# A change to a kernel

A Trainium2 kernel in Tile for eight cores. Each change is traced through the code before it is run; then its result is given, and at the end why.

## The reference

~~~python
import jax, jax.numpy as jnp
from jax import lax
import numpy as np
D_MODEL = 1024
BATCH = 1
SEQ = 1024
DEPTH = 2
N_MIXERS = 2
RMS_EPS = 1e-6
LN_EPS = 1e-5
GMLP_EXPAND = 2
GMLP_WIDTH = GMLP_EXPAND * D_MODEL
GMLP_CHUNK = 128
GMLP_GROUPS = 8
GMLP_GROUP_WIDTH = GMLP_WIDTH // GMLP_GROUPS
HEAD_DIM = 64
HEADS_PER_GROUP = D_MODEL // HEAD_DIM
DILATED_GROUPS = ((128, 1), (512, 4), (2048, 16))
N_DIL_GROUPS = len(DILATED_GROUPS)
ATTN_WIDTH = HEADS_PER_GROUP * HEAD_DIM
ATTN_BLOCK = 128
ROPE_THETA = 10000.0
N_A_LAYERS = (DEPTH + 1) // 2
N_B_LAYERS = DEPTH // 2
kernel_name = "hybrid_gmlp_dilated_attn_trunk"
def rms_norm(x, gain):
    xf = x.astype(jnp.float32)
    y = xf * lax.rsqrt(jnp.mean(xf * xf, axis=-1, keepdims=True) + RMS_EPS)
    return (y * gain.astype(jnp.float32)).astype(x.dtype)
def layer_norm(x, gain, bias):
    xf = x.astype(jnp.float32)
    mu = jnp.mean(xf, axis=-1, keepdims=True)
    var = jnp.mean(jnp.square(xf - mu), axis=-1, keepdims=True)
    y = (xf - mu) * lax.rsqrt(var + LN_EPS)
    return (y * gain.astype(jnp.float32) + bias.astype(jnp.float32)).astype(x.dtype)
def rope_tables(seq_len):
    inv_freq = 1.0 / (ROPE_THETA ** (jnp.arange(0, HEAD_DIM, 2, dtype=jnp.float32) / HEAD_DIM))
    ang = jnp.arange(seq_len, dtype=jnp.float32)[:, None] * inv_freq[None, :]
    return jnp.cos(ang), jnp.sin(ang)
def apply_rope(t, cos, sin):
    tf = t.astype(jnp.float32)
    t1, t2 = tf[..., : HEAD_DIM // 2], tf[..., HEAD_DIM // 2:]
    c = cos[None, :, None, :]
    s = sin[None, :, None, :]
    return jnp.concatenate([t1 * c - t2 * s, t2 * c + t1 * s], axis=-1).astype(t.dtype)
def gmlp_mixer(h, w_in, ln_g, ln_b, w_s, b_s, w_out):
    B, S, _ = h.shape
    proj = h @ w_in
    uv = jax.nn.gelu(proj[..., : 2 * GMLP_WIDTH], approximate=False)
    z = proj[..., 2 * GMLP_WIDTH:]
    u, v = uv[..., :GMLP_WIDTH], uv[..., GMLP_WIDTH:]
    v = layer_norm(v, ln_g, ln_b)
    n_chunks = S // GMLP_CHUNK
    vc = v.reshape(B, n_chunks, GMLP_CHUNK, GMLP_GROUPS, GMLP_GROUP_WIDTH)
    causal = jnp.tril(jnp.ones((GMLP_CHUNK, GMLP_CHUNK), dtype=bool))
    w_masked = jnp.where(causal[None], w_s, jnp.zeros_like(w_s))
    sv = jnp.einsum('gts,bnsgc->bntgc', w_masked, vc) + jnp.transpose(b_s)[None, None, :, :, None]
    sv = sv.reshape(B, S, GMLP_WIDTH)
    y = u * sv * jax.nn.silu(z)
    return y @ w_out
def dilated_window_attention(q, k, v, window, dilation):
    B, S, H, Dh = q.shape
    steps = window // dilation
    L = S // dilation
    Lp = ((L + ATTN_BLOCK - 1) // ATTN_BLOCK) * ATTN_BLOCK
    N = Lp // ATTN_BLOCK
    def to_blocks(t):
        t = t.reshape(B, L, dilation, H, Dh).transpose(0, 2, 1, 3, 4)
        t = jnp.pad(t, ((0, 0), (0, 0), (0, Lp - L), (0, 0), (0, 0)))
        return t.reshape(B, dilation, N, ATTN_BLOCK, H, Dh)
    qb, kb, vb = to_blocks(q), to_blocks(k), to_blocks(v)
    pad_prev = ((0, 0), (0, 0), (1, 0), (0, 0), (0, 0), (0, 0))
    kk = jnp.concatenate([jnp.pad(kb, pad_prev)[:, :, :-1], kb], axis=3)
    vv = jnp.concatenate([jnp.pad(vb, pad_prev)[:, :, :-1], vb], axis=3)
    scale = 1.0 / np.sqrt(HEAD_DIM)
    scores = jnp.einsum('brnihk,brnjhk->brnhij', qb.astype(jnp.float32), kk.astype(jnp.float32)) * scale
    i_idx = jnp.arange(ATTN_BLOCK)[:, None]
    j_idx = jnp.arange(2 * ATTN_BLOCK)[None, :]
    n_idx = jnp.arange(N)[:, None, None]
    rel = ATTN_BLOCK + i_idx - j_idx
    valid = (rel >= 0) & (rel <= steps)
    valid = valid[None] & ((n_idx - 1) * ATTN_BLOCK + j_idx[None] >= 0)
    scores = jnp.where(valid[None, None, :, None], scores, -jnp.inf)
    lse = jax.nn.logsumexp(scores, axis=-1)
    p = jnp.exp(scores - lse[..., None])
    o = jnp.einsum('brnhij,brnjhk->brnihk', p.astype(v.dtype), vv)
    o = o.reshape(B, dilation, Lp, H, Dh)[:, :, :L]
    o = o.transpose(0, 2, 1, 3, 4).reshape(B, S, H, Dh)
    lse = lse.transpose(0, 1, 2, 4, 3).reshape(B, dilation, Lp, H)[:, :, :L]
    lse = lse.transpose(0, 2, 1, 3).reshape(B, S, H)
    return o, lse
def dilated_attention_mixer(h, w_in, w_out, cos, sin):
    B, S, _ = h.shape
    proj = h @ w_in
    qkv_width = N_DIL_GROUPS * 3 * ATTN_WIDTH
    qkv = proj[..., :qkv_width].reshape(B, S, N_DIL_GROUPS, 3, HEADS_PER_GROUP, HEAD_DIM)
    z = proj[..., qkv_width:]
    outs, lses = [], []
    for g, (window, dilation) in enumerate(DILATED_GROUPS):
        q = apply_rope(qkv[:, :, g, 0], cos, sin)
        k = apply_rope(qkv[:, :, g, 1], cos, sin)
        o, lse = dilated_window_attention(q, k, qkv[:, :, g, 2], window, dilation)
        outs.append(o)
        lses.append(lse)
    alpha = jax.nn.softmax(jnp.stack(lses, axis=0), axis=0)
    o = jnp.einsum('gbsh,gbshk->bshk', alpha, jnp.stack(outs, axis=0).astype(jnp.float32))
    y = o.astype(h.dtype).reshape(B, S, ATTN_WIDTH) * jax.nn.silu(z)
    return y @ w_out
def setup_float32(seed: int = 0) -> dict:
    key = jax.random.key(0)
    ks = jax.random.split(key, 12)
    D = D_MODEL
    x = jax.random.normal(ks[0], (BATCH, SEQ, D), jnp.float32)
    norm_pre = 1.0 + 0.05 * jax.random.normal(ks[1], (DEPTH, D), jnp.float32)
    norm_post = 1.0 + 0.05 * jax.random.normal(ks[2], (DEPTH, D), jnp.float32)
    a_w_in = jax.random.normal(ks[3], (N_A_LAYERS, D, 3 * GMLP_WIDTH), jnp.float32) * D ** -0.5
    a_ln_g = 1.0 + 0.05 * jax.random.normal(ks[4], (N_A_LAYERS, GMLP_WIDTH), jnp.float32)
    a_ln_b = 0.02 * jax.random.normal(ks[5], (N_A_LAYERS, GMLP_WIDTH), jnp.float32)
    a_w_s = jax.random.normal(ks[6], (N_A_LAYERS, GMLP_GROUPS, GMLP_CHUNK, GMLP_CHUNK), jnp.float32) * GMLP_CHUNK ** -0.5
    a_b_s = 1.0 + 0.1 * jax.random.normal(ks[7], (N_A_LAYERS, GMLP_GROUPS, GMLP_CHUNK), jnp.float32)
    a_w_out = jax.random.normal(ks[8], (N_A_LAYERS, GMLP_WIDTH, D), jnp.float32) * GMLP_WIDTH ** -0.5
    b_w_in = jax.random.normal(ks[9], (N_B_LAYERS, D, N_DIL_GROUPS * 3 * ATTN_WIDTH + ATTN_WIDTH), jnp.float32) * D ** -0.5
    b_w_out = jax.random.normal(ks[10], (N_B_LAYERS, ATTN_WIDTH, D), jnp.float32) * ATTN_WIDTH ** -0.5
    return {"x": x, "norm_pre": norm_pre, "norm_post": norm_post,
            "a_w_in": a_w_in, "a_ln_g": a_ln_g, "a_ln_b": a_ln_b, "a_w_s": a_w_s,
            "a_b_s": a_b_s, "a_w_out": a_w_out, "b_w_in": b_w_in, "b_w_out": b_w_out}
def reference_float32(x, norm_pre, norm_post, a_w_in, a_ln_g, a_ln_b, a_w_s, a_b_s, a_w_out, b_w_in, b_w_out):
    cos, sin = rope_tables(x.shape[1])
    for i in range(DEPTH):
        h = rms_norm(x, norm_pre[i])
        j = i // N_MIXERS
        if i % N_MIXERS == 0:
            y = gmlp_mixer(h, a_w_in[j], a_ln_g[j], a_ln_b[j], a_w_s[j], a_b_s[j], a_w_out[j])
        else:
            y = dilated_attention_mixer(h, b_w_in[j], b_w_out[j], cos, sin)
        x = x + rms_norm(y, norm_post[i])
    return x
_drawn_inputs = setup_float32
def setup_float32(seed=0):
    import zlib
    import numpy as np
    out = dict(_drawn_inputs(seed))
    spreads = {}
    factors = {'a_ln_b': 5.168}
    for name, (base, spread) in spreads.items():
        noise = np.random.default_rng([zlib.crc32(name.encode()), seed]).standard_normal(out[name].shape)
        drawn = base * np.exp(spread * noise) if base else spread * noise
        out[name] = __import__('jax').numpy.asarray(drawn.astype(out[name].dtype))
    for name, factor in factors.items():
        out[name] = (out[name] * factor).astype(out[name].dtype)
    return out
def setup_inputs():
    return {k: jnp.asarray(v).astype(jnp.bfloat16) for k, v in setup_float32(0).items()}
def reference(**inputs):
    out = reference_float32(**{k: v.astype(jnp.float32) for k, v in inputs.items()})
    return jax.tree.map(lambda v: v.astype(jnp.bfloat16), out)
~~~

## The kernel

This version passes the check below. Parts that the changes do not touch are left out, as marked.

~~~python
import numpy as np
import ml_dtypes
import concourse.bass as bass
from concourse import mybir
from concourse.replica_groups import get_cc_xor_peer_info
BF = mybir.dt.bfloat16
F32 = mybir.dt.float32
I32 = mybir.dt.int32
AF = mybir.ActivationFunctionType
OP = mybir.AluOpType
GROUPS = [list(range(8))]
D = 1024
S = 1024
BIG = 1e30
NEGINF = -3e38
LANES = 3
def input_shard_spec():
    m = ("core_a", "core_b", "hbm")
    return {
        "a_ln_g": (None, m),
        "a_ln_b": (None, m),
        "a_w_s": (None, m, None, None),
        "a_b_s": (None, m, None),
    }
def _tables():
# ... lines 26 to 28 left out
    cos = np.tile(np.cos(ang).T, (4, 1))
    sin = np.tile(np.sin(ang).T, (4, 1))
# ... lines 31 to 36 left out
    j = np.arange(128)[None, :]
    add = lambda ok: np.where(ok, 0.0, -BIG)
    cur, prev = j <= i, j >= i
    res = i % 4 == j % 4
    m01 = np.concatenate([add(prev), add(cur)], 1)
    m2 = np.concatenate([add(res), add(res & cur)], 1)
    big = np.concatenate([cos, sin, m01, m2], 1).astype(bf)
    to_dil = (np.arange(32)[None, :] == i // 4).astype(np.float32)
# ... lines 45 to 49 left out
def kernel(tc, ins, outs):
# ... lines 51 to 53 left out
    PE, ACT, DVE, POOL, SP = nc.tensor, nc.scalar, nc.vector, nc.gpsimd, nc.sync
# ... lines 55 to 59 left out
    with tc.sbuf_pool(name="per", bufs=1) as per, tc.sbuf_pool(name="rot2", bufs=2) as r2, tc.psum_pool(name="ps", bufs=1) as psp:
        def bank(shape=(128, 512), dt=F32, tag="ps", nm="bk"):
            return psp.tile(list(shape), dt, name=nm, tag=tag, bufs=6 if tag == "ps" else 2)
        idt = per.tile([128, 128], BF, name="idt")
        small = per.tile([128, small_np.shape[1]], BF, name="small")
        big = per.tile([128, big_np.shape[1]], BF, name="big")
        ptab = per.tile([128, pair_np.shape[1]], F32, name="ptab")
# ... lines 67 to 70 left out
        wout = per.tile([128, 16, D], BF, name="wout")
        bw = per.tile([128, 8, 10, 128], BF, name="bw")
        bwo = per.tile([128, 8, D], BF, name="bwo")
        mhalf = per.tile([128, 8], F32, name="mhalf")
        POOL.memset(mhalf[:], -0.5)
        ones = per.tile([128, 128], BF, name="ones")
        POOL.memset(ones[:], 1.0)
        POOL.affine_select(idt[:], ones[:], [[-1, 128]], OP.is_equal, 0.0, base=0, channel_multiplier=1)
        wide = per.tile([128, 512], BF, name="wide")
        POOL.memset(wide[:], 0.0)
        gP = per.tile([128, 512], BF, name="gP")
        gQ = per.tile([128, 512], BF, name="gQ")
        gF = per.tile([128, 512], BF, name="gF")
        gF4 = per.tile([128, 256], BF, name="gF4")
        x1q = [per.tile([128, 256], F32, name=f"x1q{q}") for q in range(2)]
        xo = [per.tile([128, 512], BF, name=f"xo{h}") for h in range(2)]
        xq = [per.tile([128, 512], BF, name=f"xq{h}") for h in range(2)]
        x1 = [per.tile([128, 512], F32, name=f"x1{h}") for h in range(2)]
        s4 = [per.tile([128, 4], F32, name=f"s4{h}") for h in range(2)]
        h2T = [per.tile([128, 8, 8, 64], BF, name="h2T0"), per.tile([128, 8, 2, 8, 32], BF, name="h2T1")]
        st = per.tile([128, 8, 6], F32, name="st")
        stall = [per.tile([128, 8, 4, 6], F32, name=f"stall{h}") for h in range(2)]
        yR = [per.tile([128, 8, 2, 64], BF, name=f"yR{h}") for h in range(2)]
        h2s = [per.tile([128, 2, 4, 64], BF, name=f"h2s{h}") for h in range(2)]
        def rsqrt(pool, a, n, nm):
            y = pool.tile([128, n], F32, name="rq" + nm)
            POOL.tensor_tensor(y[:], a[:], mhalf[:, 0:n], OP.pow)
            return y
        class Exchange:
            def __init__(self, *dsts, pieces=None):
                self.dst = dsts[0]
                self.cm = tc.collective(replica_groups=GROUPS, shared_outs=list(dsts), sems=pieces or len(dsts))
                self.cc = self.cm.__enter__()
            def send(self, d_ap, s_ap, **kw):
                inc = self.cc.remote_dma_broadcast_einops(d_ap, s_ap, remote_sem=self.cc.sems[0], **kw)
                self.cc.wait_inc(self.cc.sems[0], inc, acquire=[self.dst])
                self.cm.__exit__(None, None, None)
            def send_one(self, i, dst, d_ap, s_ap, **kw):
                inc = self.cc.remote_dma_broadcast_einops(d_ap, s_ap, remote_sem=self.cc.sems[i], **kw)
                self.cc.wait_inc(self.cc.sems[i], inc, acquire=[dst])
            def send_pieces(self, d_aps, s_aps, **kw):
                incs = [self.cc.remote_dma_broadcast_einops(d, s, remote_sem=sem, **kw) for d, s, sem in zip(d_aps, s_aps, self.cc.sems)]
                for d, inc, sem in zip(d_aps, incs, self.cc.sems):
                    self.cc.wait_inc(sem, inc, acquire=[d])
                self.cm.__exit__(None, None, None)
# ... lines 116 to 121 left out
        xn = pa.tile([128, 4, D], BF, name="xn")
        xs = pa.tile([64, D], BF, name="xs")
        hs = pa.tile([128, 8, 64], BF, name="hs")
        hT1 = pa.tile([128, 8, 8, 64], BF, name="hT1")
        yA = [pa.tile([128, 8, 2, 64], BF, name=f"yA{h}") for h in range(2)]
        wv = pa.tile([128, 8, 256], BF, name="wv")
        wu = pa.tile([128, 8, 256], BF, name="wu")
        wz = pa.tile([128, 8, 256], BF, name="wz")
        g0 = pa.tile([128, 8], BF, name="g0")
        g0f = pa.tile([128, 8], F32, name="g0f")
        win = ins["a_w_in"]
        loads = []
        def load(dst, src):
            return SP.dma_start(dst, src)
        def big_load(dst, src):
            i = load(dst, src)
            if len(loads) >= LANES:
                tc.add_manual_dep(i.ins, loads[-LANES].ins.name, mybir.DependencyInfo(mybir.DependencyClass.Sync, mybir.DependencyReason.DATA), reason="few loads in flight")
            loads.append(i)
        def loadx(c):
            load(xn[:, c, :], x[0, c * 128:(c + 1) * 128, :])
        def loadw(t, off, k0=0, k1=8):
            load(t[:, k0:k1], win[0, k0 * 128:k1 * 128, bass.ds(pid * 256 + off, 256)].rearrange("(k p) n -> p k n", p=128))
        wsn = pa.tile([128, 128], BF, name="wsn")
        lng = pa.tile([128, 2], BF, name="lng")
        lnb = pa.tile([128, 2], BF, name="lnb")
        bsB = pa.tile([128, 128], BF, name="bsB")
        def halves(n):
            return slice(n * 64, n * 64 + 64), slice(n * 512, n * 512 + 512)
        smalls = []
        smalls.append(lambda: load(ptab[:], paird[:, :]))
        for n in range(2):
            ps_, cs = halves(n)
            smalls.append(lambda ps_=ps_, cs=cs: load(xo[0][ps_, :], x[0, bass.ds(pid * 64, 64), cs]))
            smalls.append(lambda ps_=ps_, cs=cs: load(gQ[ps_, :], ins["norm_pre"][1:2, cs].partition_broadcast(64)))
            smalls.append(lambda ps_=ps_, cs=cs: load(gP[ps_, :], ins["norm_post"][0:1, cs].partition_broadcast(64)))
        for n in range(2):
            ps_, cs = halves(n)
            for q in range(2):
                smalls.append(lambda n=n, q=q, cs=cs: load(xo[1][n * 64 + q * 32:n * 64 + q * 32 + 32, :], x[0, bass.ds(pid * 32 + 512 + 256 * q, 32), cs]))
            smalls.append(lambda ps_=ps_, cs=cs: load(gF[ps_, :], ins["norm_post"][1:2, cs].partition_broadcast(64)))
        with nc.allow_non_contiguous_dma(reason="small per-channel vectors"):
            loadx(0)
# ... lines 165 to 184 left out
        JS = [0, 1, 3, 4, 6, 7, 2, 5, 8, 9]
# ... lines 186 to 202 left out
        hT0 = pa.tile([128, 8, 512], BF, name="hT0")
        def hT(h, k):
            return hT0[:, k, :] if h == 0 else hT1[:, k].rearrange("p r t -> p (r t)")
        vsb = pa.tile([128, 8, 256], BF, name="vsb")
        vh = pa.tile([128, 8, 256], BF, name="vh")
        def fold(t, ks, eng):
            for k in ks:
                if eng is ACT:
                    ACT.activation(t[:, k, :], t[:, k, :], AF.Copy, scale=g0f[:, k:k + 1])
                else:
                    DVE.tensor_scalar(t[:, k, :], t[:, k, :], g0f[:, k:k + 1], None, OP.mult)
        rs_of = {}
        def sq_x(c, eng):
            junk = pa2.tile([128, D], BF, name="junk")
            ss = pa2.tile([128, 1], F32, name="ss", bufs=4)
            rs = pa2.tile([128, 1], F32, name="rs", bufs=4)
            if eng is ACT:
                ACT.activation(junk[:], xn[:, c, :], AF.Square, accum_out=ss[:])
            else:
                sb = pa2.tile([128, 1], F32, name="sb")
                ACT.activation(junk[:, 0:512], xn[:, c, 0:512], AF.Square, accum_out=ss[:])
                DVE.scalar_tensor_tensor(junk[:, 512:1024], xn[:, c, 512:1024], 1.0, xn[:, c, 512:1024], OP.mult, OP.mult, accum_out=sb[:])
            POOL.tensor_scalar(rs[:], ss[:], 1e-6 * D, sb[:] if eng is None else 0.0, OP.add, OP.add)
            POOL.tensor_tensor(rs[:], rs[:], mhalf[:, 0:1], OP.pow)
            rs_of[c] = rs
        tps = {}
        def scale_x(c):
            DVE.tensor_scalar(xn[:, c, :], xn[:, c, :], rs_of[c][:], float(D) ** 0.5, OP.mult, OP.mult)
        def tr_x(c):
            tps[c] = bank((128, 8, 128), BF, nm="tp")
            for k in range(8):
                PE.transpose(tps[c][:, k, :], xn[:, c, k * 128:(k + 1) * 128], ident)
        def evac_x(c, eng):
            (DVE.tensor_copy if eng is DVE else ACT.copy)(hT0[:, :, c * 128:(c + 1) * 128], tps[c][:])
        def own_rs():
            junk = pa2.tile([128, D], BF, name="junk")
            ss = pa2.tile([64, 1], F32, name="sso")
            rs = pa2.tile([64, 1], F32, name="rso")
            ACT.activation(junk[0:64, :], xs[:], AF.Square, accum_out=ss[:])
            POOL.tensor_scalar(rs[:], ss[:], 1e-6 * D, None, OP.add)
            POOL.tensor_tensor(rs[:], rs[:], mhalf[0:64, 0:1], OP.pow)
            return rs
        def own_scale(rs):
            DVE.tensor_scalar(xs[:], xs[:], rs[:], float(D) ** 0.5, OP.mult, OP.mult)
        def own_tr():
            tp = bank((128, 8, 64), BF, nm="tpo")
            for k in range(8):
                PE.transpose(tp[:, k, :], xs[:, k * 128:(k + 1) * 128], ident[0:64, 0:64])
            DVE.tensor_copy(hs[:], tp[:])
        def vpart(c):
            vp = bank((128, 256))
            for k in range(8):
                PE.matmul(vp[:], hT(c // 4, k)[:, c % 4 * 128:c % 4 * 128 + 128], wv[:, k, :], start=(k == 0), stop=(k == 7))
            ACT.activation(vsb[:, c, :], vp[:], AF.Gelu)
        def bn(c):
            DVE.bn_stats(st[:, c, :], vsb[:, c, :])
        def stats_send(ex, h):
            (ex.send if h else lambda d, s, **kw: ex.send_one(0, stall[0][:], d, s, **kw))(stall[h][:].rearrange("p r c s -> p r (c s)"), st[:, 4 * h:4 * h + 4, :].rearrange("p c s -> p (c s)"), repeat="R p f -> S p R f")
        def proj_A(w, h, ct, mid=()):
            p = bank()
            for k in range(8):
                if k == 4:
                    for f in mid:
                        f()
                PE.matmul(p[:], w[:, k, ct * 128:(ct + 1) * 128], hT(h, k), start=(k == 0), stop=(k == 7))
            return p
        def zpart(h, ct, later=None):
            zp = proj_A(wz, h, ct)
            zt = pa2.tile([128, 512], BF, name="zt")
            ACT.activation(zt[:], zp[:], AF.Tanh, scale=0.5)
            zz = pa2.tile([128, 512], BF, name=f"zz{ct}")
            f = lambda: DVE.scalar_tensor_tensor(zz[:], zt[:], 1.0, zp[:], OP.add, OP.mult)
            f() if later is None else later.append(f)
            return zz
        vn = {}
        def vnorm_stats(h):
            mv = pa2.tile([128, 4, 2], F32, name="mv")
            for c in range(4):
                DVE.bn_aggr(mv[:, c, :], stall[h][:, :, c, :])
            ve = pa2.tile([128, 4], F32, name="ve")
            DVE.tensor_scalar(ve[:], mv[:, :, 1], 1e-5, None, OP.add)
            vn[h] = mv, rsqrt(pa2, ve, 4, "v")
        def vnorm(h):
            mv, rsv = vn[h]
            nmr = pa2.tile([128, 4], F32, name="nmr")
            def one(c):
                DVE.tensor_scalar(vh[:, 4 * h + c, :], vsb[:, 4 * h + c, :], rsv[:, c:c + 1], nmr[:, c:c + 1], OP.mult, OP.add)
            return [lambda: DVE.scalar_tensor_tensor(nmr[:], mv[:, :, 0], -1.0, rsv[:], OP.mult, OP.mult)] + [lambda c=c: one(c) for c in range(4)]
        def spatial(h, ct, zz):
            sp = bank((128, 4, 128), tag="oz", nm="sp")
            for c in range(4):
                PE.matmul(sp[:, c, :], vh[:, 4 * h + c, ct * 128:(ct + 1) * 128], wsT[:], start=True, stop=True)
            sv = pa2.tile([128, 4, 128], BF, name="sv")
            DVE.scalar_tensor_tensor(sv[:], sp[:], hg[:, ct:ct + 1], t2[:, ct:ct + 1, :].to_broadcast([128, 4, 128]), OP.mult, OP.add)
            svz = pa2.tile([128, 512], BF, name=f"svz{ct}")
            DVE.tensor_tensor(svz[:], sv[:].rearrange("p c t -> p (c t)"), zz[:], OP.mult)
            return svz
        ugs = {}
        def upart(h, ct, svz, mid=()):
            up = proj_A(wu, h, ct, mid)
            ug = pa2.tile([128, 512], BF, name="ug")
            ACT.activation(ug[:], up[:], AF.Gelu)
            ugs[h, ct] = ug
            if svz is not None:
                umul(h, ct, svz)
        def umul(h, ct, svz):
            ug = ugs[h, ct]
            if h == 0:
                DVE.tensor_tensor(yA[h][:, :, ct, :], ug[:].rearrange("p (s t) -> p s t", s=8), svz[:].rearrange("p (s t) -> p s t", s=8), OP.mult)
            else:
                a, b = (t[:].rearrange("p (q s t) -> p s q t", q=2, s=8) for t in (ug, svz))
                DVE.tensor_tensor(yA[h][:, :, ct, :].rearrange("p s (q t) -> p s q t", q=2), a, b, OP.mult)
        def out_proj(h, mid=()):
            y2 = bank(tag="oz", nm="y2")
            for kk in range(16):
                if kk == 5:
                    for f in mid:
                        f()
                for n in range(2):
                    PE.matmul(y2[n * 64:n * 64 + 64, :], yR[h][:, kk // 2, kk % 2, :], wout[:, kk, n * 512:(n + 1) * 512], start=(kk == 0), stop=(kk == 15))
            return y2
        sums = []
        def mid_norm(h, mid=(), fill=()):
            y2 = out_proj(h, mid)
            s3 = s4[h]
            yp = r2.tile([128, 512], BF, name="yp")
            DVE.tensor_tensor(yp[:], y2[:], gP[:], OP.mult)
            junkb = r2.tile([128, 512], BF, name="junk5")
            ACT.activation(junkb[:], yp[:], AF.Square, accum_out=s3[:, 2:3])
            junk = r2.tile([128, 512], BF, name="junk5")
            ACT.activation(junk[:], y2[:], AF.Square, accum_out=s3[:, 0:1])
            junkc = r2.tile([128, 512], BF, name="junk6")
            DVE.scalar_tensor_tensor(junkc[:], yp[:], 2.0, xo[h][:], OP.mult, OP.mult, accum_out=s3[:, 1:2])
            if h == 1:
                ex_h2[1] = Exchange(h2T[1][:], pieces=2)
            yield
            pp = bank((128, 4), tag="oz", nm="pp")
            PE.matmul(pp[:], pair, s3[:], start=True, stop=True)
            c3 = r2.tile([128, 4], F32, name="c3")
            a = r2.tile([128, 1], F32, name="a0")
            DVE.tensor_scalar(a[:], pp[:, 0:1], 1.0 / D, 1e-6, OP.mult, OP.add)
            DVE.tensor_scalar(c3[:], pp[:], 1.0 / D, None, OP.mult)
            sx = r2.tile([128, 1], F32, name="sx")
            DVE.tensor_scalar(sx[:], pp[:, 3:4], 1.0 / D, 1e-6, OP.mult, OP.add)
            rs = rsqrt(r2, a, 1, "m")
            yq = r2.tile([128, 512], BF, name="yq")
# ... lines 349 to 351 left out
            t = r2.tile([128, 1], F32, name="tm")
            DVE.tensor_scalar(t[:], c3[:, 2:3], rs[:], c3[:, 1:2], OP.mult, OP.add)
            v = r2.tile([128, 1], F32, name="vm")
            DVE.tensor_scalar(v[:], t[:], rs[:], sx[:], OP.mult, OP.add)
            rs2 = rsqrt(r2, v, 1, "n")
            for _ in range(2):
                fill and fill.pop(0)()
            r12 = r2.tile([128, 1], F32, name="r12")
            DVE.tensor_tensor(r12[:], rs[:], rs2[:], OP.mult)
            d1 = r2.tile([128, 128], BF, name="d1")
            d2 = r2.tile([128, 128], BF, name="d2")
            DVE.tensor_scalar(d2[:], ident, rs2[:], None, OP.mult)
            DVE.tensor_scalar(d1[:], ident, r12[:], None, OP.mult)
            while sums:
                sums.pop(0)()
            yield
            tph = bank((128, 4, 2, 64), tag="oz", nm="tph")
            for dj in range(4):
                PE.matmul(tph[:, dj, :, :].rearrange("p n t -> p (n t)"), xq[h][:, dj * 128:dj * 128 + 128], d2[:], start=True, stop=False)
                PE.matmul(tph[:, dj, :, :].rearrange("p n t -> p (n t)"), yq[:, dj * 128:dj * 128 + 128], d1[:], start=False, stop=True)
            ACT.copy(h2s[h][:].rearrange("p n d t -> p d n t"), tph[:])
            if h == 0:
# ... lines 374 to 376 left out
            while fill:
                fill.pop(0)()
            DVE.scalar_tensor_tensor(x1[h][:], yp[:], rs[:], xo[h][:], OP.mult, OP.add)
            if h == 1:
                for q in range(2):
                    for c in range(4):
                        r0 = c // 2 * 64 + q * 32
                        SP.dma_start(x1q[q][c * 32:c * 32 + 32, :], x1[1][r0:r0 + 32, c % 2 * 256:c % 2 * 256 + 256])
            yield
        def a2a(ex, h):
            ex.send(yR[h][:].rearrange("p r c t -> p r (c t)"), yA[h][:].rearrange("p r c t -> p r (c t)"), rearrange="R P S F -> S P R F")
        ex_h2 = {}
        wsm = pa.tile([128, 128], BF, name="wsm")
        wsT = pa.tile([128, 128], BF, name="wsT")
        hbs = pa.tile([128, 128], F32, name="hbs")
        hg = pa.tile([128, 2], F32, name="hg")
        hb = pa.tile([128, 2], F32, name="hb")
        t2 = pa.tile([128, 2, 128], F32, name="t2")
        def spatial_weight():
            wsTp = bank((128, 128), BF, nm="wsTp")
            PE.transpose(wsTp[:], wsm[:], ident)
            DVE.tensor_copy(wsT[:], wsTp[:])
            DVE.tensor_scalar(hbs[:], bsB[:], 0.5, None, OP.mult)
            DVE.tensor_scalar(hg[:], lng[:], 0.5, None, OP.mult)
            DVE.tensor_scalar(hb[:], lnb[:], 0.5, None, OP.mult)
        def spatial_bias():
            rsp = bank((128, 128))
            PE.matmul(rsp[:], ones[:], wsT[:], start=True, stop=True)
            for ct in range(2):
                DVE.scalar_tensor_tensor(t2[:, ct, :], rsp[:], hb[:, ct:ct + 1], hbs[:], OP.mult, OP.add)
        def own_tokens(h):
            DVE.tensor_tensor(xq[h][:], xo[h][:], gQ[:], OP.mult)
            junk = r2.tile([128, 512], BF, name="junk5")
            ACT.activation(junk[:], xo[h][:], AF.Square, accum_out=s4[h][:, 3:4])
        warm = pa.tile([128, 1], F32, name="warm")
# ... lines 412 to 414 left out
        for _ in range(8):
# ... lines 416 to 465 left out
        zf0.pop(0)()
        svs.append(spatial(0, 1, zz1))
        umul(0, 0, svs[0])
        upart(0, 1, svs[1])
# ... lines 470 to 488 left out
        z11 = zpart(1, 1, zf)
        fill.append(zf[1])
        upart(1, 0, None, [lambda: next(m0)])
        svs = [spatial(1, 0, z10), spatial(1, 1, z11)]
        umul(1, 0, svs[0])
# ... lines 494 to 498 left out
        with tc.sbuf_pool(name="pb", bufs=1, reuse_waits="tile") as pb, tc.sbuf_pool(name="pb2", bufs=2, reuse_waits="tile") as pb2:
            qk = {(g, w): pb.tile([128, S], BF, name=f"qk{g}{w}") for g in range(3) for w in range(2)}
            V0 = pb.tile([128, 8, 128], BF, name="V0")
            V12 = pb.tile([128, 8, 2, 128], BF, name="V12")
            zzb = [pb.tile([128, 512], BF, name=f"zzb{h}") for h in range(2)]
            yB = [pb.tile([128, 512], BF, name=f"yB{h}") for h in range(2)]
            yR2 = pb.tile([128, 8, 64], BF, name="yRb")
            yRq = pb.tile([128, 2, 8, 32], BF, name="yRq")
            xf = wout[:, 0:4, :].rearrange("p a (b f) -> p (a b) f", b=2)
            xfq = wout[:, 4:8, :].rearrange("p a (b f) -> p (a b) f", b=4).rearrange("p (q r) f -> p q r f", q=2)
            def hk(h, k):
                return h2T[h][:, k].rearrange("p r t -> p (r t)") if h == 0 else h2T[h][:, k].rearrange("p q r t -> p (q r t)")
            def perm(ap):
                return ap.rearrange("p (i r) -> p r i", r=4)
            roped = {}
            def P(hf, g, w, *mid):
# ... lines 515 to 520 left out
                raw = pb2.tile([128, 512], BF, name="raw")
# ... lines 522 to 524 left out
                ra = pb2.tile([128, 512], BF, name="ra")
                rb = pb2.tile([128, 512], BF, name="rb")
# ... lines 527 to 533 left out
            def R(hf, g, w, defer=False):
                ra, rb = roped[hf, g, w]
                rp = bank()
                PE.matmul(rp[:], rot, rb[:], start=True, stop=True)
                def add():
                    if g == 0:
                        DVE.tensor_tensor(qk[g, w][:, hf * 512:hf * 512 + 512], rp[:], ra[:], OP.add)
                    else:
                        dv = qk[g, w][:].rearrange("p (r n i) -> p r n i", r=4, n=2)[:, :, hf, :]
                        DVE.tensor_tensor(dv, perm(rp[:]), perm(ra[:]), OP.add)
                sums.append(add) if defer else add()
            def qblocks(hf, g):
                if g == 0:
                    return [(b - 4 * hf, b, b > 0) for b in range(4 * hf, 4 * hf + 4)]
                return [(r, 2 * r + hf, hf == 1) for r in range(4)]
            def scores(hf, g, e, mx, zs, split):
# ... lines 550 to 559 left out
                nm = pb2.tile([128, 2, 2], F32, name="nm", bufs=3)
                def maxima(i):
                    li, qb, hp = blks[i]
                    nn = 256 if hp else 128
                    for h in range(2):
                        sc[h, li] = pb2.tile([128, 256], F32, name="sc", bufs=8)
                        DVE.tensor_tensor_reduce(sc[h, li][:, 0:nn], tl[h][:, i * 256:i * 256 + nn], mk[:, 256 - nn:256], 1.0, NEGINF, OP.add, OP.max, accum_out=mx[:, h * 4 + li:h * 4 + li + 1])
                def negate(i, n):
                    DVE.tensor_scalar(nm[:, :, i:i + n], mx.rearrange("p (h b) -> p h b", h=2)[:, :, e + i:e + i + n], -0.125, None, OP.mult)
                def rest():
                    maxima(1)
                    negate(1, 1)
                maxima(0)
                if split:
                    negate(0, 1)
                    rests.append(rest)
                else:
                    if hf == 1:
# ... lines 578 to 580 left out
                def one(h, li, nn):
                    pt = pb2.tile([128, 256], BF, name="pt", bufs=26) if nn == 256 else pb2.tile([128, 128], BF, name="ps", bufs=18)
                    ACT.activation(pt[:, 0:nn], sc[h, li][:, 0:nn], AF.Exp, bias=nm[:, h, li - e:li - e + 1], scale=0.125, accum_out=zs[:, h * 4 + li:h * 4 + li + 1])
                    pts[hf, g, h, li] = pt
                for li, qb, hp in blks:
                    for h in range(2):
                        pend.append(lambda h=h, li=li, nn=256 if hp else 128: one(h, li, nn))
            pend = []
            rests = []
            def exps(n=4):
                while pend and n:
                    pend.pop(0)()
                    n -= 1
            pts = {}
            def to_dilated(S0, MZ):
                ex_ = pb2.tile([128, 4, 4, 4], F32, name="exd")
                DVE.tensor_tensor(ex_[:], S0[:].rearrange("p (c b) -> p b c", b=4).unsqueeze(3).to_broadcast([128, 4, 4, 4]),
                                  is_res.unsqueeze(1).unsqueeze(1).to_broadcast([128, 4, 4, 4]), OP.mult)
                def move():
                    bm = bank((128, 16), nm="bm")
                    for b in range(4):
                        PE.matmul(bm[32 * b:32 * b + 32, :], to_dil, ex_[:, b, :, :].rearrange("p c r -> p (c r)"), start=True, stop=True, tile_position=(0, 32 * b))
                    DVE.tensor_copy(MZ[:, :, 0, :], bm[:].rearrange("p (s x) -> p s x", s=2))
                return move
            def weights(MZ, n=2):
                M = pb2.tile([128, 8], F32, name="Mj")
                DVE.tensor_reduce(M[:], MZ[:, 0, :, :].rearrange("p g x -> p x g"), mybir.AxisListType.X, OP.max)
                d = pb2.tile([128, 3, 8], F32, name="dj")
                DVE.tensor_tensor(d[:], MZ[:, 0, :, :], M[:].unsqueeze(1).to_broadcast([128, 3, 8]), OP.subtract)
                e = pb2.tile([128, 3, 8], F32, name="ej")
                exps(n)
                ACT.activation(e[:], d[:], AF.Exp, scale=0.125)
                exps()
                yield
                w = pb2.tile([128, 3, 8], F32, name="wj")
                DVE.tensor_tensor(w[:], e[:], MZ[:, 1, :, :], OP.mult)
                zt = pb2.tile([128, 8], F32, name="zj")
                DVE.tensor_reduce(zt[:], w[:].rearrange("p g x -> p x g"), mybir.AxisListType.X, OP.add)
                DVE.reciprocal(zt[:], zt[:])
                a = pb2.tile([128, 3, 8], F32, name="aj")
                DVE.scalar_tensor_tensor(a[:], e[:], 0.5, zt[:].unsqueeze(1).to_broadcast([128, 3, 8]), OP.mult, OP.mult)
                yield a
            def to_tokens(a):
                ex_ = pb2.tile([128, 4, 4, 2], BF, name="ext")
                DVE.tensor_tensor(ex_[:], a[:, 0, :].rearrange("p (h r) -> p r h", h=2).unsqueeze(2).to_broadcast([128, 4, 4, 2]),
                                  is_blk.unsqueeze(1).unsqueeze(3).to_broadcast([128, 4, 4, 2]), OP.mult)
                def move():
                    bm = bank((128, 8), nm="bm")
                    for r in range(4):
                        PE.matmul(bm[:], to_tok[:, 3 - r:131 - r], ex_[:, r, :, :].rearrange("p b h -> p (b h)"), start=(r == 0), stop=(r == 3))
                    a0 = pb2.tile([128, 4, 2], F32, name="a0t")
                    DVE.tensor_copy(a0[:].rearrange("p b h -> p (b h)"), bm[:])
                    return a0
                return move
            def diagonals(hf, g, ag, engs=(DVE,), lis=range(4)):
                dg = {}
                for li in lis:
                    for h in range(2):
                        dg[li, h] = pb2.tile([128, 128], BF, name="dg", bufs=24)
                        eng = engs[(li * 2 + h) % len(engs)]
                        if eng is ACT:
                            ACT.activation(dg[li, h][:], ident, AF.Copy, scale=ag(h, li))
                        else:
                            eng.tensor_scalar(dg[li, h][:], ident, ag(h, li), None, OP.mult)
                return dg
            def weighted_banks(hf, g, dg, q=None):
                units = [(li, qb, kb, 128 * (hp and kb == qb)) for li, qb, hp in qblocks(hf, g) for kb in ((qb - 1, qb) if hp else (qb,)) if q is None or g or li // 2 == q]
                nu, cs = (2, slice(0, 128)) if q is None or g == 0 else (4, slice(q * 64, q * 64 + 64))
                for u0 in range(0, len(units), nu):
                    us = units[u0:u0 + nu]
                    tp = bank((128, nu, 2, 256 // nu), nm="tw")
                    for u, (li, qb, kb, off) in enumerate(us):
                        for h in range(2):
                            PE.matmul(tp[:, u, h, :], pts[hf, g, h, li][:, off:off + 128], dg[li, h][:, cs], start=True, stop=True, skip_group_check=True)
                    n = len(us)
                    pw = pb2.tile([128, 512], BF, name="pw", bufs=12)
                    pw = pw[:].rearrange("p (u h n) -> p u h n", u=nu, h=2)
                    turn[0] += 1
                    (ACT.copy if turn[0] % 3 else DVE.tensor_copy)(pw[:, 0:n], tp[:, 0:n])
                    yield g, pw, us
            turn = [0]
            def add_values(O, bk, started, q=None):
                g, pw, us = bk
                for u, (li, qb, kb, off) in enumerate(us):
                    for h in range(2):
# ... lines 666 to 674 left out
                        PE.matmul(dst, lv, p, start=h not in started, stop=True, skip_group_check=True)
                        started.add(h)
            def v0proj(hf, *mid):
                vp = bank((128, 512))
                for b in range(4):
                    if b == 3 - hf:
                        for f in mid:
                            f()
                    for k in range(8):
                        PE.matmul(vp[:, b * 128:b * 128 + 128], hk(hf, k)[:, b * 128:b * 128 + 128], bw[:, k, 6, :], start=(k == 0 and b == 0), stop=(k == 7), skip_group_check=True)
                return lambda eng: eng(V0[:, 4 * hf:4 * hf + 4, :].rearrange("p b n -> p (b n)"), vp[:])
            def v12proj(hf, r0, *mid):
                vp = bank((128, 2, 256))
                for e in range(2):
                    if e:
                        for f in mid:
                            f()
                    for k in range(8):
                        PE.matmul(vp[:, e, :], hk(hf, k)[:, r0 + e::4], bw[:, k, 7:9, :].rearrange("p j n -> p (j n)"), start=(k == 0 and e == 0), stop=(k == 7), skip_group_check=True)
                vdst = V12[:].rearrange("p (r n) g k -> p r n (g k)", n=2)[:, r0:r0 + 2, hf, :]
                return lambda eng: eng(vdst, vp[:])
            def zproj(hf):
                p = bank(nm="zb")
                for k in range(8):
                    PE.matmul(p[:], bw[:, k, 9, :], hk(hf, k), start=(k == 0), stop=(k == 7))
                zt = pb2.tile([128, 512], BF, name="ztb", bufs=1)
                yield
                ACT.activation(zt[:], p[:], AF.Tanh, scale=0.5)
                yield
                DVE.scalar_tensor_tensor(zzb[hf][:], zt[:], 1.0, p[:], OP.add, OP.mult)
                yield
            def gather0(cc, q, src):
                for arm in tc.SwitchCoreId([mybir.EngineType.Pool], n=128):
                    r = arm.logical % 8
                    to = get_cc_xor_peer_info(arm.logical, r)
                    cc.remote_dma(xfq[:, q, r, :], src[:], remote_sem=cc.sems[2 + q], pid=to.peer_pid, routing_id=to.peer_routing_id, dma_engine_mask=to.peer_dma_mask)
                    if r == 0:
                        inc = sum(get_cc_xor_peer_info(arm.logical + p, p).peer_dma_mask.bit_count() for p in range(8))
                        cc.wait_inc(cc.sems[2 + q], inc, acquire=[xfq[:, q]])
                ov = out[0].rearrange("(h r t) f -> h t r f", h=4, t=32)
                for c in range(4):
                    (SP, ACT)[c % 2 * q].dma_start(ov[2 + q][:, :, c * 256:c * 256 + 256], xfq[c * 32:c * 32 + 32, q])
            none = lambda: None
            def finish_quarter(q):
                o2 = bank((128, 256), tag="oz", nm="o2q")
                for k in range(8):
                    for c in range(4):
                        PE.matmul(o2[c * 32:c * 32 + 32, :], yRq[:, q, k, :], bwo[:, k, c * 256:c * 256 + 256], start=(k == 0), stop=(k == 7), tile_position=(0, 32 * c))
                yield
                ss = pb2.tile([128, 1], F32, name="ssq")
                junk = pb2.tile([128, 256], BF, name="junkq", bufs=1)
                ACT.activation(junk[:], o2[:], AF.Square, accum_out=ss[:])
                og = pb2.tile([128, 256], F32, name="ogq")
                DVE.tensor_tensor(og[:], o2[:], gF4[:], OP.mult)
                yield
                pp = bank((128, 4), nm="ppq")
                PE.matmul(pp[:, 0:1], quad, ss[:], start=True, stop=True)
                a = pb2.tile([128, 1], F32, name="aq")
                DVE.tensor_scalar(a[:], pp[:, 0:1], 1.0 / D, 1e-6, OP.mult, OP.add)
                rs = rsqrt(pb2, a, 1, "q")
                yield
                x2 = pb2.tile([128, 256], BF, name="x2q")
                DVE.scalar_tensor_tensor(x2[:], og[:], rs[:], x1q[q][:], OP.mult, OP.add)
                yield x2
            def finish(hf, mid=(), fill=()):
                o2 = bank(tag="oz", nm="o2")
                for k in range(8):
                    if k == 6:
                        for f in mid:
                            f()
                    for n in range(2):
                        PE.matmul(o2[n * 64:n * 64 + 64, :], yR2[:, k, :], bwo[:, k, n * 512:(n + 1) * 512], start=(k == 0), stop=(k == 7))
                ss = pb2.tile([128, 1], F32, name="ssb")
                junk = pb2.tile([128, 512], BF, name="junkb", bufs=1)
                ACT.activation(junk[:], o2[:], AF.Square, accum_out=ss[:])
                ex = Exchange(xf)
                yield
                pp = bank((128, 4), tag="oz", nm="ppb")
                PE.matmul(pp[:, 0:1], pair, ss[:], start=True, stop=True)
                a = pb2.tile([128, 1], F32, name="ab")
                DVE.tensor_scalar(a[:], pp[:, 0:1], 1.0 / D, 1e-6, OP.mult, OP.add)
                og = pb2.tile([128, 512], F32, name="og", bufs=1)
                DVE.tensor_tensor(og[:], o2[:], gF[:], OP.mult)
                rs = rsqrt(pb2, a, 1, "b")
                for f in fill:
                    f()
                yield
                x2 = pb2.tile([128, 512], BF, name="x2", bufs=1)
                POOL.tensor_scalar(og[:], og[:], rs[:], None, OP.mult)
                POOL.tensor_tensor(x2[:], og[:], x1[hf][:], OP.add)
                ex.send(xf, x2[:], repeat="R p f -> S p R f")
                ov = out[0].rearrange("(h r t) f -> h t r f", h=2, t=64)
                for n in range(2):
                    SP.dma_start(ov[0][:, :, n * 512:(n + 1) * 512], xf[n * 64:n * 64 + 64, :, :])
                yield
            def front(hf, t1, t2, t3, t4):
                S0 = pb2.tile([128, 16], F32, name="S0")
                MZ = pb2.tile([128, 2, 3, 8], F32, name="MZ")
                def Sc(g, e, split=False):
                    mx, zs = (S0[:, 0:8], S0[:, 8:16]) if g == 0 else (MZ[:, 0, g, :], MZ[:, 1, g, :])
                    return lambda: scores(hf, g, e, mx, zs, split)
                def Ro(g, w, defer=False):
                    return lambda: R(hf, g, w, defer)
                moves = []
                def dil():
                    moves.append(to_dilated(S0, MZ))
                def undil():
                    moves[0]()
                P(hf, 0, 0)
                t1()
                P(hf, 0, 1, Ro(0, 0))
                t2()
                P(hf, 1, 0, Ro(0, 1))
                t3()
                P(hf, 1, 1, Ro(1, 0), Sc(0, 0, True))
                t4()
                if hf == 0:
                    side = mid_norm(1, [exps, Ro(1, 1), Sc(0, 2)], [Sc(1, 2), lambda: None, lambda: P(hf, 2, 1, Ro(2, 0, True))])
                    next(side)
                    P(hf, 2, 0, Sc(1, 0, True))
                    next(side)
                    v0proj(hf, Ro(2, 1), dil)(ACT.copy)
                    exps()
                    next(side)
                    v12proj(hf, 0, Sc(2, 0))(DVE.tensor_copy)
                    Sc(2, 2)()
                    exps()
                    undil()
                    w = weights(MZ)
                    next(w)
                else:
                    P(hf, 2, 0, Ro(1, 1), Sc(0, 2, True))
                    P(hf, 2, 1, Ro(2, 0), Sc(1, 0, True))
                    side = finish(0, [exps, Ro(2, 1), Sc(1, 2), dil])
                    next(side)
                    exps()
                    v0proj(hf, lambda: next(side), Sc(2, 0))(ACT.copy)
                    exps()
                    next(side)
                    v12 = v12proj(hf, 0, Sc(2, 2), undil)
                    w = weights(MZ, 4)
                    next(w)
                    v12(DVE.tensor_copy)
                z = zproj(hf)
                next(z)
                next(z)
                def ag(g):
                    return lambda h, li: a[:, g, h * 4 + li:h * 4 + li + 1]
                if hf == 0:
                    v12 = v12proj(hf, 2)
                    a = next(w)
                    move0 = to_tokens(a)
                    d1 = diagonals(hf, 1, ag(1))
                    d2 = diagonals(hf, 2, ag(2), (POOL,) * 6 + (DVE,) * 2)
                    return move0, d1, d2, [lambda: v12(ACT.copy), lambda: next(z)]
                a = next(w)
                move0 = to_tokens(a)
                d1 = diagonals(hf, 1, ag(1), lis=(0, 1))
                a0 = []
                v12 = v12proj(hf, 2, lambda: a0.append(move0()))
                d1.update(diagonals(hf, 1, ag(1), lis=(2, 3)))
                d2 = diagonals(hf, 2, ag(2), (POOL, ACT) * 3 + (DVE,) * 2)
                return a0[0], d1, d2, lambda: v12(ACT.copy), lambda: next(z)
            def tail(hf, move0, d1, d2, late):
                O = bank(tag="oz", nm="O")
                started = set()
                bks = []
                def run(g, dg):
                    for bk in weighted_banks(hf, g, dg):
                        bks.append(bk)
                        if len(bks) > 3 and len(bks) % 2 == 0:
                            for b in bks[-4:-2]:
                                add_values(O, b, started)
                        yield
                turn[0] = 0
                yield from run(1, d1)
                for f in late:
                    f()
                a0 = move0()
                d0 = diagonals(hf, 0, lambda h, li: a0[:, li, h:h + 1])
                yield from run(2, d2)
                yield from run(0, d0)
                ex = Exchange(yR2[:])
                for bk in bks[-2:]:
                    add_values(O, bk, started)
                DVE.tensor_tensor(yB[hf][:], O[:], zzb[hf][:], OP.mult)
                ex.send(yR2[:], yB[hf][:].rearrange("p (s t) -> p s t", s=8), rearrange="R P S F -> S P R F")
            def tail_quarters(a0, d1, d2, copy_v12, gate):
                def diag0(*lis):
                    return diagonals(1, 0, lambda h, li: a0[:, li, h:h + 1], (DVE, POOL), lis)
                d0 = diag0(0, 1)
                copy_v12()
                ex = Exchange(yRq[:], xfq, pieces=4)
                cc = ex.cc
                O, started, bks = {}, {}, []
                def add(i):
                    q, bk = bks[i]
                    if q not in O:
                        O[q], started[q] = bank(tag="oz", nm="Oq"), set()
                    add_values(O[q], bk, started[q], q)
                    if i % 6 == 5:
                        c = slice(q * 256, q * 256 + 256)
                        DVE.tensor_tensor(yB[1][:, c], O[q][:, 0:256], zzb[1][:, c], OP.mult)
                        inc = cc.remote_dma_broadcast_einops(yRq[:, q], yB[1][:, c].rearrange("p (s t) -> p s t", s=8), remote_sem=cc.sems[q], rearrange="R P S F -> S P R F")
                        cc.wait_inc(cc.sems[q], inc, acquire=[yRq[:, q]])
                turn[0] = 0
                for q in range(2):
                    for g, dg in ((1, d1), (2, d2), (0, d0)):
                        for bk in weighted_banks(1, g, dg, q):
                            bks.append((q, bk))
                            if len(bks) == 3:
                                gate()
                                d0.update(diag0(2, 3))
                            if len(bks) > 3:
                                add(len(bks) - 4)
                for i in range(9, 12):
                    add(i)
                ms = ms_cm
                for q in range(2):
                    f = finish_quarter(q)
                    next(f)
                    if q == 0:
                        scratch = bank(nm="scratch")
                        for _ in range(2):
                            PE.matmul(scratch[:], ones[:], wide[:], start=True, stop=True)
                    next(f)
                    next(f)
                    x2 = next(f)
                    ms.__exit__(None, None, None)
                    gather0(cc, q, x2)
                    if q == 0:
                        ms = tc.manual_schedule(engines={mybir.EngineType.PE, mybir.EngineType.Activation, mybir.EngineType.DVE, mybir.EngineType.Pool})
                        ms.__enter__()
                ex.cm.__exit__(None, None, None)
            tl0 = tail(0, *front(0, none, lambda: own_tokens(1), none, none))
            def some(n):
                return lambda: [next(tl0, None) for _ in range(n)]
            tail_quarters(*front(1, some(3), some(3), some(3), some(4)))
~~~

## The check

Each version is built for the chip and then run in the instruction-level simulator with its race detector on. The run must end, and the outputs must be finite and agree with the reference within bounds. A version can fail by a data race, a semaphore race, a deadlock, NaN or inf, wrong values, a read of memory that it has not written, or a refusal by the build. The simulator fills memory that was never written with NaN and refuses most reads of bytes that still belong to an earlier tile. Tile gives a tile its slot at its first write; tiles of one tag take their slots in the order in which the code first writes them, while other ready work may be reordered; a deadlock over slots is found when the kernel is built.

## Change 1, to the kernel above

~~~diff
--- before.py
+++ after.py
@@ -829,10 +829,9 @@
                     return move0, d1, d2, [lambda: v12(ACT.copy), lambda: next(z)]
                 a = next(w)
                 move0 = to_tokens(a)
-                d1 = diagonals(hf, 1, ag(1), lis=(0, 1))
-                a0 = []
-                v12 = v12proj(hf, 2, lambda: a0.append(move0()))
-                d1.update(diagonals(hf, 1, ag(1), lis=(2, 3)))
+                d1 = diagonals(hf, 1, ag(1))
+                v12 = v12proj(hf, 2)
+                a0 = [move0()]
                 d2 = diagonals(hf, 2, ag(2), (POOL, ACT) * 3 + (DVE,) * 2)
                 return a0[0], d1, d2, lambda: v12(ACT.copy), lambda: next(z)
             def tail(hf, move0, d1, d2, late):
@@ -878,17 +877,23 @@
                         inc = cc.remote_dma_broadcast_einops(yRq[:, q], yB[1][:, c].rearrange("p (s t) -> p s t", s=8), remote_sem=cc.sems[q], rearrange="R P S F -> S P R F")
                         cc.wait_inc(cc.sems[q], inc, acquire=[yRq[:, q]])
                 turn[0] = 0
-                for q in range(2):
-                    for g, dg in ((1, d1), (2, d2), (0, d0)):
-                        for bk in weighted_banks(1, g, dg, q):
-                            bks.append((q, bk))
-                            if len(bks) == 3:
-                                gate()
-                                d0.update(diag0(2, 3))
-                            if len(bks) > 3:
-                                add(len(bks) - 4)
-                for i in range(9, 12):
-                    add(i)
+                gens = [(q, gen) for q in range(2) for gen in [(bk for g, dg in ((1, d1), (2, d2), (0, d0)) for bk in weighted_banks(1, g, dg, q))]]
+                def transposes(q):
+                    for _, bk in zip(range(3), gens[q][1]):
+                        bks.append((q, bk))
+                def adds(i):
+                    for j in range(i, i + 3):
+                        add(j)
+                transposes(0)
+                gate()
+                d0.update(diag0(2, 3))
+                transposes(0)
+                adds(0)
+                transposes(1)
+                adds(3)
+                transposes(1)
+                adds(6)
+                adds(9)
                 ms = ms_cm
                 for q in range(2):
                     f = finish_quarter(q)
~~~

### Trace

**Step 1. Hunks in order.**
- Front, hf == 1: `d1` is built by one `diagonals(hf, 1, ag(1))` over all four `li` (tag "dg", bufs 24). `v12proj(hf, 2)` loses its mid callback, so `move0()` (tag "ps" bank "bm", tile "a0t") is emitted after both `e` halves.
- `tail_quarters`: the nested loops become `gens`, a list of two (q, generator) pairs, consumed in threes by `transposes(q)`. `add` runs in threes through `adds`. Touched: tags "ps" (tw), "pw" (12), "oz" (O), "dg", and the semaphores `cc.sems[0..1]` through `add`.

**Step 2. Front hunk: is the order of "dg" tiles or the data changed?** `diagonals` loops `for li in lis: for h in range(2)`, so one call over `range(4)` writes the same eight tiles in the same order as calls over (0, 1) and (2, 3). The engine tuple is `(DVE,)` either way. Totals for hf 1 are 8 for d1, 8 for d2, 4 for `diag0(0, 1)` and 4 for `diag0(2, 3)`, 24 in all. The 24 of hf 0 are last read in `tail(0)`. That generator has 2 + 2 + 4 yields, since hf 0 gives 4, 4 and 7 units at `nu` = 2. The `some` calls make 13 `next` calls, so its emission ends before these writes. No slot wait turns back on itself.

**Step 3. `move0` moved: who writes `a0` before its first read?** `a0 = [move0()]` is executed before `return a0[0], ...`. `move` does four PE matmuls into "bm", then `DVE.tensor_copy(a0...)`. `diag0(0, 1)` reads it later in `tail_quarters`. The tile is written under that name first. The vp bank is no longer open around a foreign bank, and its group starts with `start=(k == 0 and e == 0)` in its own bank. This closes.

**Step 4. "ps" slots (6).** When the tail begins, "zb" waits for `gate` and vp for `copy_v12()`, which is emitted first. Each "tw" bank is evacuated by the copy into `pw` before its `yield`. `gate()` comes after three transposes. At most zb, vp, bm and three tw banks are in question, and every release is emitted before, or does not depend on, later tw writes. The order of bank first writes up to the gate is tw, tw, tw. This closes.

**Step 5. `zip(range(3), gens[q][1])`: is an item lost between calls?** `zip` asks `range` first. At exhaustion `range` stops it before the generator is advanced. So three banks are taken per call. Bank counts for hf 1: g 1 has four `li` with hp true, 8 units, `nu` = 4, two banks. g 2 gives two. g 0 with a `q` has two `li`, 4 units, `nu` = 2, two banks. Six per generator, taken as 3 + 3. `bks` reaches 12 and `adds(0), (3), (6), (9)` cover indices 0 to 11 after they are appended: 6 entries at `adds(0)`, 9 at `adds(3)`, 12 at `adds(6)`. The index bound holds.

**Step 6. `d0` keys: can a lookup fail?** The tuple `((1, d1), (2, d2), (0, d0))` is the outermost iterable of the generator expression, so it is evaluated at creation, holding the dict object. `d0.update(diag0(2, 3))` mutates that dict before the second `transposes(0)`, which is where g 0 begins (bank 4). All eight keys exist whatever `li` is asked for. This closes without a KeyError.

**Step 7. Which `q` does each generator pass to `weighted_banks`?** The expression is `weighted_banks(1, g, dg, q)` inside a generator expression inside a list comprehension whose own loop is `for q in range(2)`. Only the outermost iterable, the tuple, is evaluated at creation. The inner iterable `weighted_banks(1, g, dg, q)` is evaluated when the generator runs, once per `g`. There `q` is a free name, bound to the comprehension's cell, shared by both generators.

By hand: the comprehension runs q = 0, makes generator A; q = 1, makes generator B; it ends with the cell at 1. No generator has been advanced yet. `transposes(0)` then advances A, which calls `weighted_banks(1, 1, d1, 1)`, not with 0. The parameter `q` of `transposes` is a different name and does not enter A. The pair's own stored `q` is never used, only `gens[q][1]`. The later `for q in range(2)` of `tail_quarters` is another scope's name and does not rewrite the cell.

**Step 8. Effect on the numbers.** In `weighted_banks` with q = 1 and g 1: `cs = slice(q * 64, q * 64 + 64)` is 64:128 instead of 0:64. The matmul `dg[li, h][:, cs]` therefore yields the weighted probabilities of query positions 64 to 127 of each block. The bank is recorded as `bks.append((q, bk))` with the argument 0, so `add` sends it to `O[0]` with `add_values(O[q], bk, started[q], q)`, q = 0. For g 2 the same happens. For g 0 the filter `li // 2 == q` keeps li 2 and 3 instead of 0 and 1.

Thus `O[0]` receives the dilated groups' outputs for the second quarter's queries in the first quarter's places, and the local group from blocks 2 and 3. Generator B is right, so `O[1]` is right.

**Step 9. Could it first end as something else?** Shapes agree: both slices are 64 wide and unit counts are the same, so `pw` and tp fill identically. Every `pts[1, g, h, li]` exists, because the second generator reads the same ones anyway. The destination lines of `add_values` are left out; where li 2 or 3 lands for q = 0 is not printed, but the groups 1 and 2 already carry the wrong queries. An out-of-range index there cannot be excluded, though O is a full 512-column bank. No read of unwritten memory shows in the printed lines.

**Step 10. Remaining: send and finish.** `i % 6 == 5` fires at i = 5 and 11, writes `yB[1][:, 0:256]` and then `[256:512]`, and sends on `sems[0]` and `sems[1]` once each, with one `wait_inc` each. `O` needs two "oz" slots, O[0] released by its DVE multiply. Neither count nor order makes a new wait. `finish_quarter(0)` then normalises a wrong `yRq[:, 0]`; the values are finite, since softmax weights and V are finite.

**Step 11. Weighing.** Slots, banks, keys and semaphores close. The late binding of `q` is certain on every schedule: a quarter of the tokens get attention from other query positions, after which the post norm keeps the error at the size of the branch itself. The forecast is finite but wrong output, with a small share for a failure in the unprinted destination lines.

Verdict before the run: it gives wrong values (chance of passing: 3 in 100).

### Result

The version gave wrong values.

~~~text
AssertionError: relative error 3.391710e-01 > 2e-2
assert 0.33917097569079546 < 0.02
~~~

## Trying a fix

Step 7 found this fault: both generators read the comprehension's `q` only when they run, so the first one calls `weighted_banks` with 1. The check's relative error of 0.339 against the bound 0.02 fits step 8's misplaced queries. The repair must bind `q` for each generator at its creation.

~~~diff
--- before.py
+++ after.py
@@ -878,5 +878,8 @@
                         cc.wait_inc(cc.sems[q], inc, acquire=[yRq[:, q]])
                 turn[0] = 0
-                gens = [(q, gen) for q in range(2) for gen in [(bk for g, dg in ((1, d1), (2, d2), (0, d0)) for bk in weighted_banks(1, g, dg, q))]]
+                def quarter_banks(q):
+                    for g, dg in ((1, d1), (2, d2), (0, d0)):
+                        yield from weighted_banks(1, g, dg, q)
+                gens = [(q, quarter_banks(q)) for q in range(2)]
                 def transposes(q):
                     for _, bk in zip(range(3), gens[q][1]):
~~~

Each call of `quarter_banks` has its own `q`, so the first generator takes columns 0:64 for groups 1 and 2 and `li` 0 and 1 for group 0, the second 64:128 and `li` 2 and 3. The names `d1`, `d2` and `d0` are not rebound, and `d0.update` changes the same dict. Bank counts stay 3 + 3 per quarter, and at most six `pw` tiles await their adds against 12 slots. The remaining risk is a slot or ordering fault in the grouped order, though wrong values show that the build and the run ended. Chance of passing: 93 in 100.

The patched version passed the check.

The pass confirms the repair: each call of `quarter_banks` keeps its own `q`, with no ordering added. It cures the fault and gives up nothing of the change, since the grouped `transposes` and `adds` and the front hunk stay. The risk of a slot or ordering fault named in the forecast did not show in the check; the patched version was not run on a chip.

## Why change 1 failed

The rule is Python's, seen in the code: a generator expression evaluates only its outermost iterable when it is made, and reads every other free name when it runs. The earlier nested loops called `weighted_banks(1, g, dg, q)` directly, so the call bound the current `q` as its argument. The emitted program is itself wrong, so a chip would give wrong results too (not run).

The trace in hindsight. Step 7 decided it, and it holds. Recounted: six banks per generator (two for each group, at 8, 8 and 4 units with four, four and two units a bank), twelve in all; 24 "dg" tiles for hf 1; 13 `next` calls against eight yields in `tail(0)`.

The pass of the patched version settles that the slots, banks, `d0` keys and sends of steps 2 to 6 and 10 close in the check, with the grouped order kept. Step 9 left open where li 2 or 3 lands in `add_values` when its `q` is 0. Those lines are left out; the failing run shows only that the build and run did not stop on them, and in the patched version the case no longer arises for group 0.

To carry over. When loops are turned into generators that run later, check which outer variables each body reads at every advance, because a generator expression evaluates only its outermost iterable when it is made. Compare the value seen at each advance with the label stored beside each result.
